# A change to a kernel

A Trainium2 kernel in raw Bass. Each change is traced through the code before it is run; then its result is given, and at the end why.

## The inputs

From the reference program:

~~~python
D_MODEL = 1024
BATCH = 1
SEQ = 1024
DEPTH = 2
DEC_BATCH = 8
DEC_SEQ = 4
PAST_LEN = 512
PAGE_SIZE = 128
N_MIXERS = 2
N_A_LAYERS = (DEPTH + 1) // 2
N_B_LAYERS = DEPTH // 2
N_HEADS = 8
HEAD_DIM = D_MODEL // N_HEADS
N_KV_HEADS = 2
GROUP = N_HEADS // N_KV_HEADS
IDX_HEADS = 8
IDX_DIM = 64
TOPK_MAX = 256
Q_BLOCK = 128
POOL_WINDOWS = (2, 4, 8, 16)
N_POOL_GROUPS = len(POOL_WINDOWS)
POOL_GROUP_DIM = D_MODEL // N_POOL_GROUPS
POOL_STATE = max(POOL_WINDOWS) - 1
D_FF = 4 * D_MODEL
RMS_EPS = 1e-6
Q_W = N_HEADS * HEAD_DIM
KV_W = N_KV_HEADS * HEAD_DIM
QI_W = IDX_HEADS * IDX_DIM
PROJ_SPLITS = (Q_W, Q_W + KV_W, Q_W + 2 * KV_W, Q_W + 2 * KV_W + QI_W, Q_W + 2 * KV_W + QI_W + IDX_DIM)
D_PROJ = Q_W + 2 * KV_W + QI_W + IDX_DIM + IDX_HEADS
kernel_name = 'dsa_pool_hybrid_step'
_drawn_inputs = setup_inputs
def setup_inputs(seed: int = 0) -> dict:
    key = jax.random.key(seed)
    ks = jax.random.split(key, 24)
    f32 = jnp.float32
    n_pages = PAST_LEN // PAGE_SIZE
    n_used = DEC_BATCH * n_pages
    n_pool = n_used + n_used // 4
    def nrm(k, shape, s):
        return jax.random.normal(k, shape, f32) * s
    page_table = jax.random.permutation(ks[6], n_pool)[:n_used].reshape(DEC_BATCH, n_pages).astype(jnp.int32)
    return {
        'x_prompt': nrm(ks[0], (BATCH, SEQ, D_MODEL), 1.0),
        'x_sample': nrm(ks[1], (DEC_BATCH, DEC_SEQ, D_MODEL), 1.0),
        'cache_k': nrm(ks[2], (N_A_LAYERS, n_pool, PAGE_SIZE, N_KV_HEADS, HEAD_DIM), 1.0),
        'cache_v': nrm(ks[3], (N_A_LAYERS, n_pool, PAGE_SIZE, N_KV_HEADS, HEAD_DIM), 1.0),
        'cache_kidx': nrm(ks[4], (N_A_LAYERS, n_pool, PAGE_SIZE, IDX_DIM), 1.0),
        'state_pool': nrm(ks[5], (N_B_LAYERS, DEC_BATCH, POOL_STATE, D_MODEL), 1.0),
        'page_table': page_table,
        'c_prompt': nrm(ks[7], (BATCH, D_MODEL), 1.0),
        'c_sample': nrm(ks[8], (DEC_BATCH, D_MODEL), 1.0),
        'norm_mix_g': 1.0 + nrm(ks[9], (DEPTH, D_MODEL), 0.05),
        'norm_ffn_g': 1.0 + nrm(ks[10], (DEPTH, D_MODEL), 0.05),
        'w_mod': nrm(ks[11], (DEPTH, D_MODEL, 6 * D_MODEL), 0.5 * D_MODEL ** -0.5),
        'b_mod': nrm(ks[12], (DEPTH, 6 * D_MODEL), 0.02),
        'dsa_w_in': nrm(ks[13], (N_A_LAYERS, D_MODEL, D_PROJ), D_MODEL ** -0.5),
        'dsa_w_o': nrm(ks[14], (N_A_LAYERS, N_HEADS * HEAD_DIM, D_MODEL), (N_HEADS * HEAD_DIM) ** -0.5),
        'pool_w': nrm(ks[15], (N_B_LAYERS, N_POOL_GROUPS, POOL_GROUP_DIM, POOL_GROUP_DIM), POOL_GROUP_DIM ** -0.5),
        'pool_scale': 1.0 + nrm(ks[16], (N_B_LAYERS, D_MODEL), 0.1),
        'w_up': nrm(ks[17], (DEPTH, D_MODEL, D_FF), D_MODEL ** -0.5),
        'w_down': nrm(ks[18], (DEPTH, D_FF, D_MODEL), D_FF ** -0.5),
        'final_norm_g': 1.0 + nrm(ks[19], (D_MODEL,), 0.05),
    }
def setup_inputs(seed=0):
    import zlib
    import numpy as np
    out = dict(_drawn_inputs(seed))
    spreads = {}
    factors = {}
    for name, (base, spread) in spreads.items():
        noise = np.random.default_rng([zlib.crc32(name.encode()), seed]).standard_normal(out[name].shape)
        drawn = base * np.exp(spread * noise) if base else spread * noise
        out[name] = __import__('jax').numpy.asarray(drawn.astype(out[name].dtype))
    for name, factor in factors.items():
        out[name] = (out[name] * factor).astype(out[name].dtype)
    return out
~~~

## The kernel

This version passes the check below. Parts that the changes do not touch are left out, as marked.

~~~python
from contextlib import ExitStack
import numpy as np
import concourse.bass as bass
from concourse import mybir
ALU = mybir.AluOpType
ACT = mybir.ActivationFunctionType
F32 = mybir.dt.float32
F32R = mybir.dt.float32r
I32 = mybir.dt.int32
D = 1024
SEQ = 1024
NB = 8
DT = 4
# ... lines 14 to 16 left out
HEADS = 8
# ... lines 18 to 21 left out
ID = 64
# ... lines 23 to 26 left out
P = 128
KT8 = D // P
NS = NB * DT
ROWS = SEQ + NS
NC = 3
CW = ROWS // NC
LASTP = SEQ - 2 * CW
TILES = SEQ // P
# ... lines 35 to 46 left out
LATE, EARLY = slice(0, 4), slice(4, 7)
LATE_V, LATE_A, EARLY_A, EARLY_V = [0, 1], [2, 3], [4, 5], 6
SIGNED = slice(2, 6)
# ... lines 50 to 59 left out
G_O = G_IN + 3 * N_IN
G_POOL = G_O + 24
H2 = ROWS // 2
HQ = H2 // 2
KH = KT8 // 2
# ... lines 65 to 71 stand in the diff
C_ID, C_CM, C_ONE, C_EH, C_SEL, C_RB, C_CMS, C_INV = 0, 128, 256, 260, 388, 452, 708, 712
C_K = C_INV + 64
C_1 = C_K + 35
C_FOLD = C_1 + P
C_ALL = C_FOLD + 9
# ... lines 77 to 112 left out
        past = (past_b[:, None] == new_b[None, :]) & (past_s[:, None] >= PS + 1 + new_t[None, :] - w)
# ... lines 114 to 118 left out
def hybrid_step(nc, x_prompt, x_sample, cache_k, cache_v, cache_kidx, state_pool, page_table, c_prompt, c_sample,
# ... lines 120 to 122 left out
    with ctx:
        top = [(nc.sbuf_base + 63) // 64 * 64]
        def at(name, shape, dt, offset):
            assert offset + 4 * int(np.prod(shape[1:])) <= nc.sbuf_usable_end, name
            return nc.alloc_sbuf_tensor_at(name, shape, dt, offset=offset)
# ... lines 128 to 133 left out
            def put(name, shape, dt=F32):
                offset = here[0]
                here[0] = (offset + 4 * int(np.prod(shape[1:])) + 31) // 32 * 32
                return at(name, shape, dt, offset)
# ... lines 138 to 164 left out
        put = region(r1)
# ... lines 166 to 175 left out
        put = region(s1)
# ... lines 177 to 184 left out
        h1 = ts.manual_sbuf_range[1]
        hrow = at("hrow", [P, 2, SEQ], F32, h1)
        put = region(h1 + 8 * CW * NC)
        band = put("band", [P, B_ALL])
        hrow_p = at("hrow_p", [PS, D], F32, hrow.manual_sbuf_range[0])
        srow = put("srow", [NB * PS, D])
        hrow_s = at("hrow_s", [P, D], F32, hlo.manual_sbuf_range[0] + 7 * 4 * ROWS)
        root_sb = at("root_sb", [P, SEQ], F32, hlo.manual_sbuf_range[0] + 5 * 4 * ROWS)
        tt2 = at("tt2", [P, 2, SEQ], F32, diag.manual_sbuf_range[0])
        assert tt2.manual_sbuf_range[1] <= tt.manual_sbuf_range[1]
        xb = x.manual_sbuf_range[0]
        ops = x.manual_sbuf_range[1]
        put = region(xb)
        c1, c5, u2 = (put(name, [P, H2]) for name in ("c1", "c5", "u2"))
# ... lines 199 to 207 stand in the diff
        ohi = [at(f"ohi_{i}", [P, KH, H2], F32R, ops + 2 * OPB * i + OPB) for i in range(7)]
        out7 = [at(f"out7_{i}", [P, KH, H2], F32, ops + OPB * (6 + i)) for i in range(7)]
        raw_a21_0 = at("raw_a21_0", [P, KH, KH * P], F32, ops + OPB * (6 + 3))
        sq2 = at("sq2", [P, 4, H2], F32, ops + OPB * 13)
        x12 = at("x12", [P, KH, H2], F32, ops + OPB * 13)
        put = region(ops + OPB * 12)
# ... lines 214 to 216 left out
        assert norm2[3].manual_sbuf_range[1] <= ops + OPB * 13
        rb = ops + OPB * 14
# ... lines 219 to 221 left out
        r32 = [at(f"r32_{i}", [P, KH, P], F32, ring_base(i)) for i in range(12)]
        rlo = [at(f"rlo_{i}", [P, KH, P], F32R, ring_base(i)) for i in range(12)]
        rhi = [at(f"rhi_{i}", [P, KH, P], F32R, ring_base(i) + WB) for i in range(12)]
        d_base = [rb + 8 * WB, rb, rb + 16 * WB]
        d32 = [at(f"d32_{i}", [P, KH, KH * P], F32, d_base[i]) for i in range(3)]
        dlo = [at(f"dlo_{i}", [P, KH, KH * P], F32R, d_base[i]) for i in range(3)]
# ... lines 228 to 230 left out
        put = region(r1)
        yrow = put("yrow", [P, 4, D])
        put = region(x.manual_sbuf_range[0])
# ... lines 234 to 248 left out
        put = region(s1)
# ... lines 250 to 252 left out
        put = region(s1)
# ... lines 254 to 263 left out
        put = region(qi.manual_sbuf_range[0])
# ... lines 265 to 267 left out
        put = region(r1)
# ... lines 269 to 275 left out
        put = region(kts.manual_sbuf_range[0])
# ... lines 277 to 280 left out
        put = region(r1)
# ... lines 282 to 315 left out
        vchain, pchain = sem("vchain"), sem("pchain")
        vt_t, vr_done, kiwi_moved = sem("vt_t"), sem("vr_done"), sem("kiwi_moved")
        out_st = sem("out_st")
        krow_t, krow_done, krow_wi = sem("krow_t"), sem("krow_done"), sem("krow_wi")
# ... lines 320 to 326 left out
        a_counted, v_counted, cnt_zero = sem("a_counted"), sem("v_counted"), sem("cnt_zero")
# ... lines 328 to 417 left out
        def load_unit(sp, u, dst, src, first=False):
# ... lines 419 to 421 left out
            sp.dma_start(dst, src).then_inc(raw_in[u % 2], 16)
# ... lines 423 to 429 left out
        def split_unit_lo(pool, u, slot):
            pool.wait_ge(hi_ready, u + 1)
            pool.tensor_tensor(wlo[:, slot, :], wraw[:, slot, :], whi[:, slot, :], ALU.subtract).then_inc(lo_ready, 1)
# ... lines 433 to 454 left out
        def residual(dve, g, c, d, layer, gate, ps=None):
            dve.wait_ge(down_ready, g + 1)
            dve.wait_ge(down_empty, g)
            ps = bank(3 + c) if ps is None else ps
# ... lines 459 to 482 left out
        def square(act, n, d, c):
            src = x[:, d, c * CW:(c + 1) * CW]
            if d == 0:
                act.activation(acc[:, c, :], src, ACT.Square).then_inc(acc_first, 1)
# ... lines 487 to 490 left out
            act.activation(sq[:, i % 4, :], src, ACT.Square).then_inc(sq_ready, 1)
# ... lines 492 to 544 left out
        def sample_scaled(dve, n, layer, shift, dst):
# ... lines 546 to 548 left out
            for t in range(DT):
                src = four(ts[:])[:, :, :, t]
# ... lines 551 to 575 left out
        def split_rows_vector(dve, n, layer, shift):
            def lower(i):
# ... lines 578 to 581 left out
                dve.scalar_tensor_tensor(out=hlo[:, d, r], in0=tt[:, i % 4, 0:w],
                                         scalar=mod[:, layer, shift + d, 0:1], in1=hhi[:, d, r],
                                         op0=ALU.add, op1=ALU.subtract).then_inc(lo_done, 1)
            norm_diagonals(dve, n)
            for i in range(24):
                if i == 16:
                    sample_scaled(dve, n, layer, shift, ts[:]).then_inc(t_ready, 1)
                    dve.wait_ge(hh_ready, 17)
                    dve.tensor_tensor(hlo[:, :, SEQ:ROWS], ts[:], hhi[:, :, SEQ:ROWS],
                                      ALU.subtract).then_inc(hs_done, 1)
# ... lines 592 to 601 left out
        with nc.Block() as block:
            @block.sync
            def _(sp):
# ... lines 605 to 611 left out
                def load_x(i):
                    if i >= 4:
                        sp.wait_ge(xt_ready, i - 3)
                    src = x_prompt[0, i * P:(i + 1) * P, :] if i < TILES else x_sample.rearrange("b t d -> (b t) d")
                    sp.dma_start(xrow[0:src.shape[0], i % 4, :], src).then_inc(xrow_in[i % 4], 16)
# ... lines 617 to 620 left out
                for i, src in enumerate((norm_mix_g, norm_ffn_g)):
                    sp.dma_start(vrow[16 * i:16 * i + 16, 0, :],
                                 src.rearrange("l (a b) -> (l a) b", b=P)).then_inc(vrow_in, 16)
# ... lines 624 to 864 left out
        with nc.Block() as block:
# ... lines 866 to 1035 left out
            def _(dve):
# ... lines 1037 to 1049 left out
                def index_queries(odd):
                    for h in range(odd, IH, 2):
                        src = qit[:, h // 2, :] if odd else qi[0:ID, h // 2, SEQ:ROWS]
                        dve.tensor_copy(qis[:, :, h * DT:(h + 1) * DT],
                                        src.rearrange("p (b t) -> p b t", t=DT)).then_inc(qprep, 1)
                def weights_of(i):
                    dve.wait_ge(krow_done, i + 1)
                    dve.tensor_copy(wiq[:, i, :], krow[:, i, KW + ID:KW + ID + IH]).then_inc(krow_wi, 1)
# ... lines 1058 to 1060 left out
                for n, (t, h, c) in enumerate(logit_list):
# ... lines 1062 to 1064 left out
                    if h == 0 and c == 0:
                        dve.wait_ge(krow_wi, t + 1)
# ... lines 1067 to 1114 left out
        with nc.Block() as block:
# ... lines 1116 to 1234 left out
            def _(dve):
# ... lines 1236 to 1278 left out
                def count(m, col):
                    z = sel_scores(col)
                    if m:
                        dve.wait_ge(v_counted, m)
                    dve.tensor_scalar(junk_v[:, 0:z.shape[1]], z, cand_f[:, col:col + 1], None, ALU.is_lt, ALU.add,
                                      accum_out=cnt[:, col:col + 1]).then_inc(v_counted, 1)
                for n in range(BITS):
# ... lines 1286 to 1327 left out
                    dve.wait_ge(v_counted, 3 * n + 3)
                    dve.wait_ge(a_counted, 4 * n + 4)
                    late = update(n, LATE, cand_late)
# ... lines 1331 to 1377 left out
        with nc.Block() as block:
# ... lines 1379 to 1456 left out
            def _(dve):
# ... lines 1458 to 1496 left out
                for G in range(2):
                    dve.wait_ge(sres_t, G + 1)
                    for h in range(HEADS):
                        g = h // GROUP
                        src = bank(6 + G)[:, g * P:(g + 1) * P].rearrange("p (b h t) -> p h b t", h=HEADS, t=DT)
# ... lines 1502 to 1620 left out
        A11, A12, A21, A22 = range(4)
# ... lines 1622 to 1624 left out
        def lsem(signal, used, total):
            per_layer[signal.name] = total
            counted[signal.name] = used
            return signal
        DMA = 16
        a_in = [[lsem(s, n, DMA * GROUPS // 2) for s, n in pairs] for pairs in (
            [(s, 32) for s in mraw_in], [(mraw1_in[0], 224), (xrow_in[0], 48), (krow_t, 9), (kts_t, 16)])]
        x_first_st, x_rest_st = lsem(vn_in, 16, 2 * DMA), lsem(vs_st, 16, (KT8 - 2) * DMA)
        x_scaled, x_shifted, x_smp = lsem(sp_done, 2, 2 * KT8), lsem(sexp_done, 2, 2 * KT8), lsem(mk_done, 2, 1)
        x_t, x_hi, x_lo = lsem(sneg_done, 2, 4), lsem(spt_done, 4, 7), lsem(smask_done, 1, 7)
        a_sum = lsem(rec_done, 64, 4 * GROUPS)
        u_whi, u_wlo, u_mm = (lsem(s, n, 7 * GROUPS) for s, n in ((exp_done, 64), (prob_done, 64), (qk_ready, 64)))
        c1_done, c5_done, u2_done = (lsem(s, n, GROUPS) for s, n in ((p_copied, 96), (srows_done, 2), (kts_done, 8)))
        r12_done, r22_done, r11_done, r21_done = (lsem(s, n, GROUPS) for s, n in (
            (neg_done, 64), (pv_empty, 16), (kts1_done, 8), (kit_done, 8)))
        h_relu, h_done, h_t = lsem(lg_relu, 80, 3 * GROUPS), lsem(srelu_done, 2, 4 * GROUPS), lsem(lg_used, 80, 4 * GROUPS)
        sp_st = [lsem(s, n, DMA * GROUPS) for s, n in (
            (krow_st[0], 96), (krow_st[1], 64), (krow_st[2], 64), (krow_st[3], 64), (kir_in[0], 256), (kir_in[1], 256),
            (crow_in, 32))]
        da_in = [lsem(s, n, DMA * KBLOCKS) for s, n in (
            (xrow_in[1], 32), (xrow_in[2], 32), (xrow_in[3], 32), (pt_in, 16))]
        o_in = [lsem(s, n, DMA * len(range(i, UNITS, 3))) for i, (s, n) in enumerate((
            (kpg_in[0], 256), (kpg_in[1], 256), (qit_in, 16)))]
# ... lines 1648 to 1654 stand in the diff
        def ring(g, pos):
            return (7 * g + pos + 4) % 12
        def slot_free(g, pos):
            return 7 * g + pos - 11
        def load_up(sp, layer, g, w):
            kb, j = divmod(g, KH)
            m = 2 * KH * kb + j + (KH if w in (A21, A22) else 0)
            r = 0 if w in (A11, A21) else KH * P
            sp.dma_start(r32[ring(g, A_POS[w])][:], w_up[layer, r:r + KH * P, m * P:(m + 1) * P].rearrange(
                "(k p) c -> p k c", p=P)).then_inc(a_in[g % 2][w], 16)
        def load_first(sp, layer):
            for w in (A11, A21, A22, A12):
# ... lines 1667 to 1673 left out
        with nc.Block() as block:
# ... lines 1675 to 1723 left out
            def _(dve):
# ... lines 1725 to 1728 left out
                for i in range(24):
# ... lines 1730 to 1732 left out
                    dve.tensor_tensor(hlo[:, k, r], qt[:, k, r], hhi[:, k, r], ALU.subtract).then_inc(vlo, 1)
# ... lines 1734 to 1736 left out
        def mlp_block(layer):
            n_in, n_out = 2 * layer + 1, 2 * layer + 2
            SHIFT, SCALE, GATE = 24, 32, 40
            LAST = GROUPS - 1
            UL = UNITS - 7
            def past(signal, n):
                return signal, counted[signal.name] + layer * per_layer[signal.name] + n
            xs = nc.dram_tensor(f"x_spill{layer}", [P, KT8, ROWS], F32, kind="Internal").ap()
            hid = nc.dram_tensor(f"hid_spill{layer}", [UNITS, P, KH * H2], F32, kind="Internal").ap()
            def dbank(i):
                return pair[i % 4][:, :, 0:HQ]
            def two(a):
                return a.rearrange("p (q c) -> p q c", q=2)
            def flat(a):
# ... lines 1751 to 1762 stand in the diff
            def ring_place(i):
                return i - sum(f < i for f in FIRSTS)
            with nc.Block() as block:
                @block.sync
                def _(sp):
                    def spill(g, i, src):
                        kb, j = divmod(g, KH)
                        sp.dma_start(hid[7 * kb + i, :, j * H2:(j + 1) * H2], src).then_inc(sp_st[i], 16)
                    def spill_blocks(g):
                        sp.wait_ge(*past(h_done, 4 * g + 2))
                        spill(g, D_P3, sp7[:, I_B22, :])
                        sp.wait_ge(*past(h_t, 4 * g + 1))
                        spill(g, D_P7, sp7[:, I_T3, :])
                        sp.wait_ge(*past(h_done, 4 * g + 3))
                        spill(g, D_P1, sp7[:, I_B11, :])
                        sp.wait_ge(*past(h_t, 4 * g + 2))
                        spill(g, D_P5, sp7[:, I_T1, :])
                        sp.wait_ge(*past(h_t, 4 * g + 3))
                        spill(g, D_P6, sp7[:, I_T2, :])
# ... lines 1782 to 1786 left out
                    def load_ring(g, w):
# ... lines 1788 to 1790 left out
                        if free > 0:
                            sp.wait_ge(*past(u_mm, free))
                        load_up(sp, layer, g, w)
                    def load_operand(v):
                        kb, i = divmod(v, 7)
                        if v < 3:
                            sp.wait_ge(*past(u_mm, 7 * LAST + oslot(v) + 1))
                        else:
                            sp.wait_ge(*past(d_mm, 4 * (v - 2)))
                        sp.wait_ge(*past(sp_st[i], 16 * KH * (kb + 1)))
                        sp.dma_start(flat(o32[oslot(v)]), hid[v]).then_inc(o_in[v % 3], 16)
                    def load_down(kb, w, dst):
                        r = (2 * kb + (w in (A12, A22))) * KH * P
                        c = KH * P * (w in (A21, A22))
                        sp.dma_start(dst[:], w_down[layer, r:r + KH * P, c:c + KH * P].rearrange(
                            "(k p) c -> p k c", p=P)).then_inc(da_in[w], 16)
                    for d in range(2):
                        sp.dma_start(xs[:, d, :], x[:, d, :]).then_inc(x_first_st, 16)
                    load_ring(1, A11)
                    load_ring(1, A21)
                    for d in range(2, KT8):
                        sp.dma_start(xs[:, d, :], x[:, d, :]).then_inc(x_rest_st, 16)
                    for g in range(GROUPS):
                        load_ring(g + 1, A12)
                        if g:
                            spill_last(g - 1)
                        load_ring(g + 1, A22)
                        load_ring(g + 2, A11)
# ... lines 1819 to 1825 stand in the diff
                            sp.wait_ge(*past(u_mm, 7 * LAST + O_T3 + 1))
                            load_down(0, A21, raw_a21_0)
                        spill_blocks(g)
# ... lines 1829 to 1858 stand in the diff
                            else:
                                sp.dma_start(x[:, 0:KH, :], xs[:, 0:KH, :]).then_inc(x_early_in, 16)
                    if layer == 0:
                        sp.wait_ge(*past(d_mm, 4 * (UNITS - 1)))
                        sp.dma_start(srow[:], state_pool[0].rearrange("b s d -> (b s) d")).then_inc(srow_in, 16)
# ... lines 1864 to 1872 left out
                def _(act):
                    def up_hi(g, pos):
                        if g > LAST:
# ... lines 1876 to 1899 left out
                    def copy1(g):
                        act.wait_ge(*past(u_mm, 7 * g + 1))
# ... lines 1902 to 1907 left out
                        act.activation(two(c1[:]), dbank(3 * g), ACT.Copy).then_inc(c1_done, 1)
                    def copy5(g):
                        act.wait_ge(*past(u_mm, 7 * g + 2))
                        if g:
                            act.wait_ge(*past(r22_done, g))
                        act.activation(two(c5[:]), dbank(3 * g + 1), ACT.Copy).then_inc(c5_done, 1)
                    def copy_u2(g):
                        act.wait_ge(*past(u_mm, 7 * g + 3))
                        if g:
                            act.wait_ge(*past(r12_done, g))
                        act.activation(two(u2[:]), dbank(3 * g), ACT.Copy).then_inc(u2_done, 1)
# ... lines 1919 to 1923 left out
                    def last_squared(g):
                        a = sp7[:, I_B21, :]
                        act.wait_ge(*past(u_mm, 7 * g + 7))
                        act.wait_ge(*past(sp_st[D_P2], 16 * g))
                        act.wait_ge(*past(h_t, 4 * g))
                        act.activation(two(a), dbank(3 * g), ACT.Relu).then_inc(r21_done, 1)
                        act.wait_ge(*past(r21_done, g + 1))
# ... lines 1931 to 1938 stand in the diff
                            act.wait_ge(*past(d_sum, 4 * kb + {D_P7: 1, D_P5: 2, D_P6: 3, D_P3: 4}[i]))
                        if v < 3:
                            act.wait_ge(*past(u_mm, 7 * LAST + (0, 3, 7)[v] if v else 7 * (LAST - 1) + 6))
                        else:
                            act.wait_ge(*past(d_mm, 4 * (v - 2)))
                        act.activation(dhi[v % 3][:], src[:], ACT.Copy).then_inc(d_whi, 1)
# ... lines 1945 to 1995 left out
                    for i, (t, h) in enumerate(SQUARES):
                        src = x[:, t, h * H2:(h + 1) * H2]
                        act.wait_ge(*past(x_final, i + 1))
                        if i in FIRSTS:
                            act.wait_ge(*past(d_mm, 4 * (UNITS - 2)))
                            act.activation(acc2[:, h, :], src, ACT.Square).then_inc(sq2_first, 1)
                        else:
# ... lines 2003 to 2005 left out
                            act.activation(sq2[:, k % 4, :], src, ACT.Square).then_inc(sq2_ready, 1)
# ... lines 2007 to 2012 left out
                def _(pool):
                    for g in range(GROUPS):
                        for pos in range(7):
                            s = ring(g, pos)
                            pool.wait_ge(*past(u_whi, hi_count(g, pos)))
                            if pos == 0:
                                pool.wait_ge(*past(a_sum, 4 * g + 4))
# ... lines 2020 to 2028 stand in the diff
                                               ALU.subtract).then_inc(d_wlo, 1)
                    for i, (t, h) in enumerate(SQUARES):
                        if i in FIRSTS:
                            continue
# ... lines 2033 to 2038 left out
                def _(pe):
                    def product(out, w_hi, w_lo, b_hi, b_lo, c, fresh):
                        for q in range(2):
                            for k in range(KH):
                                for w, b in ((w_hi, b_hi), (w_hi, b_lo), (w_lo, b_hi)):
                                    last = pe.matmul(out[:, q, 0:HQ], w[:, k, c], b[:, k, q * HQ:(q + 1) * HQ],
                                                     start=(fresh and k == 0 and w is w_hi and b is b_hi),
                                                     stop=(k == KH - 1 and w is w_lo), skip_group_check=True)
                        return last
                    norm_spread(pe, n_in)
                    for g in range(GROUPS):
                        for pos in range(7):
# ... lines 2051 to 2067 left out
                            if pos == 5:
                                if g == 0:
                                    pe.wait_ge(*past(x_smp, 1))
                                else:
                                    pe.wait_ge(*past(r12_done, g))
                            if pos == 6:
                                pe.wait_ge(*past(r22_done, g + 1))
                            s = ring(g, pos)
                            b = 3 * g + (0, 1, 0, 1, 0, 2, 0)[pos]
                            product(pair[b % 4], rhi[s], rlo[s], ohi[pos], olo[pos], slice(0, P),
                                    pos in (0, 1, 5)).then_inc(u_mm, 1)
                    for u in range(UNITS):
                        for mp in range(KH):
# ... lines 2081 to 2085 left out
                            pe.wait_ge(*past(d_wlo, n + 1))
                            if n == 0:
                                pe.wait_ge(*past(r11_done, LAST))
                            elif n == 1:
                                pe.wait_ge(*past(r21_done, GROUPS))
                            elif n == 2:
                                pe.wait_ge(*past(r12_done, GROUPS))
                            elif n == 3:
                                pe.wait_ge(*past(r11_done, GROUPS))
                            else:
                                pe.wait_ge(*past(d_read, n - 3))
                            product(pair[n % 4], dhi[u % 3], dlo[u % 3], ohi[oslot(u)], olo[oslot(u)],
                                    slice(mp * P, (mp + 1) * P), True).then_inc(d_mm, 1)
# ... lines 2099 to 2105 left out
                def _(dve):
                    def weight_sums(g):
                        if g > LAST:
                            return
                        def free(pos):
                            if slot_free(g, pos) > 0:
                                dve.wait_ge(*past(u_mm, slot_free(g, pos)))
                        a11, s1, s2, s4, a21, a12, a22 = (r32[ring(g, pos)][:] for pos in range(7))
                        dve.wait_ge(*past(a_in[g % 2][A21], 16 * (g // 2 + 1)))
                        dve.wait_ge(*past(a_in[g % 2][A22], 16 * (g // 2 + 1)))
                        free(1)
                        dve.tensor_tensor(s1, a21, a22, ALU.add).then_inc(a_sum, 1)
                        dve.wait_ge(*past(a_in[g % 2][A11], 16 * (g // 2 + 1)))
                        free(2)
                        dve.wait_ge(*past(a_sum, 4 * g + 1))
                        dve.tensor_tensor(s2, s1, a11, ALU.subtract).then_inc(a_sum, 1)
                        dve.wait_ge(*past(a_in[g % 2][A12], 16 * (g // 2 + 1)))
                        free(3)
                        dve.wait_ge(*past(a_sum, 4 * g + 2))
                        dve.tensor_tensor(s4, a12, s2, ALU.subtract).then_inc(a_sum, 1)
                        dve.tensor_tensor(a21, a11, a21, ALU.subtract).then_inc(a_sum, 1)
# ... lines 2127 to 2135 left out
                    def samples():
# ... lines 2137 to 2139 left out
                        for t in range(DT):
                            src = four(ts2[:])[:, :, :, t]
# ... lines 2142 to 2151 left out
                    def x_lower(pos):
                        dve.wait_ge(*past(x_hi, pos + 1))
                        dve.tensor_tensor(olo[pos][:], o32[pos][:], ohi[pos][:], ALU.subtract).then_inc(x_lo, 1)
                    def x_sum(dst, a, b):
                        dve.tensor_tensor(dst[:], a[:], b[:], ALU.subtract).then_inc(x_t, 1)
                    def read12(g):
                        dve.wait_ge(*past(u_mm, 7 * g + 4))
# ... lines 2159 to 2161 left out
                        dve.tensor_tensor(two(b12[:]), dbank(3 * g + 1), two(u2[:]), ALU.add).then_inc(r12_done, 1)
                    def read22(g):
                        dve.wait_ge(*past(u_mm, 7 * g + 5))
                        dve.wait_ge(*past(c5_done, g + 1))
                        dve.wait_ge(*past(sp_st[D_P3], 16 * g))
                        dve.tensor_tensor(two(sp7[:, I_B22, :]), dbank(3 * g), two(c5[:]), ALU.add).then_inc(r22_done, 1)
                    def read11(g):
                        dve.wait_ge(*past(u_mm, 7 * g + 6))
                        dve.wait_ge(*past(c1_done, g + 1))
                        dve.wait_ge(*past(sp_st[D_P1], 16 * g))
                        dve.tensor_tensor(two(sp7[:, I_B11, :]), dbank(3 * g + 2), two(c1[:]), ALU.add
                                          ).then_inc(r11_done, 1)
                    def hidden_sums(g):
                        b11, t3, t1, t4, t2, b22, b21 = (sp7[:, i, :] for i in range(7))
                        dve.wait_ge(*past(h_done, 4 * g + 2))
                        dve.wait_ge(*past(sp_st[D_P7], 16 * g))
                        dve.tensor_tensor(t3, b22, b12[:], ALU.subtract).then_inc(h_t, 1)
                        dve.wait_ge(*past(h_done, 4 * g + 3))
                        dve.wait_ge(*past(sp_st[D_P5], 16 * g))
                        dve.tensor_tensor(t1, b12[:], b11, ALU.subtract).then_inc(h_t, 1)
                        dve.wait_ge(*past(h_t, 4 * g + 2))
                        dve.wait_ge(*past(sp_st[D_P6], 16 * g))
                        dve.tensor_tensor(t2, b22, t1, ALU.subtract).then_inc(h_t, 1)
                    def hidden_last(g):
                        dve.wait_ge(*past(h_done, 4 * g + 4))
                        dve.wait_ge(*past(h_t, 4 * g + 3))
# ... lines 2188 to 2239 stand in the diff
                    def gate(d):
                        return mod[:, layer, GATE + d, 0:1]
                    def add_gated(d, cols, src):
                        a = x[:, d, cols]
                        return dve.scalar_tensor_tensor(out=a, in0=src, scalar=gate(d), in1=a, op0=ALU.mult,
                                                        op1=ALU.add)
                    def sample_end(d, mp, src):
                        tmp = gated2[:, d, :]
                        chain(dve, dve.tensor_tensor(tmp.rearrange("p (b t) -> p b t", t=DT),
                                                     src[:, mp, SEQ - H2:H2].rearrange("p (b t) -> p b t", t=DT),
                                                     mod[:, layer, GATE + d, 1:9].unsqueeze(2).to_broadcast([P, NB, DT]),
# ... lines 2251 to 2277 stand in the diff
                    norm_diagonals(dve, n_in)
                    weight_sums(0)
                    for i in range(8):
                        scaled(i)
                    samples()
# ... lines 2283 to 2308 left out
                    for g in range(1, GROUPS):
                        hidden_last(g - 1)
                        read12(g)
                        weight_sums(g + 1)
                        read22(g)
                        if g == LAST:
                            operand_lo(0)
# ... lines 2316 to 2367 stand in the diff
                            last_p2(mp - 1)
                    last_p2(KH - 1)
        mlp_block(0)
        def pooled_in(d):
# ... lines 2372 to 2374 left out
        with nc.Block() as block:
# ... lines 2376 to 2516 left out
            def _(dve):
                def lower(d):
                    dve.wait_ge(pooled_hi, d + 1)
                    dve.tensor_tensor(hlo[:, d, 0:SEQ], pooled_in(d), hhi[:, d, 0:SEQ], ALU.subtract).then_inc(vlo, 1)
# ... lines 2521 to 2534 left out
                for s in range(1, KT8 + 2):
# ... lines 2536 to 2542 left out
                    if s == 3:
                        dve.wait_ge(spooled_hi, 1)
                        dve.tensor_tensor(hlo[:, :, SEQ:ROWS], bank(4)[:, 0:KT8 * NS].rearrange("p (k c) -> p k c", k=KT8),
                                          hhi[:, :, SEQ:ROWS], ALU.subtract).then_inc(spooled_lo, 1)
# ... lines 2547 to 2647 left out
~~~

## The check

Each version is built for the chip and then run in the instruction-level simulator with its race detector on. The run must end, and the outputs must be finite and agree with the reference within bounds. A version can fail by a data race, a semaphore race, a deadlock, NaN or inf, wrong values, a read of memory that it has not written, or a refusal by the build. The simulator fills memory that was never written with NaN and refuses most reads of bytes that still belong to an earlier tile.

## Change 1, to the kernel above

~~~diff
--- before.py
+++ after.py
@@ -65,7 +65,7 @@
 GROUPS = 4 * D // (2 * P)
 KBLOCKS = GROUPS // KH
 I_B11, I_T3, I_T1, I_T4, I_T2, I_B22, I_B21 = range(7)
-D_P1, D_P7, D_P5, D_P4, D_P6, D_P3, D_P2 = range(7)
+D_P1, D_P7, D_P6, D_P5, D_P4, D_P3, D_P2 = range(7)
 O_B11, O_T1, O_T2, O_B22, O_T3, O_B21, O_T4 = range(7)
 HI_TURN = [0, 5, 6, 1, 2, 3, 4]
 UNITS = 7 * KBLOCKS
@@ -199,9 +199,10 @@
         sp7 = put("sp7", [P, 7, H2])
         b12 = put("b12", [P, H2])
         put = region(xb)
-        raw_a12, raw_a22, raw_a21, raw_a11 = (put(name, [P, KH, KH * P]) for name in (
-            "raw_a12", "raw_a22", "raw_a21", "raw_a11"))
-        assert b12.manual_sbuf_range[1] <= raw_a11.manual_sbuf_range[0] and raw_a11.manual_sbuf_range[1] <= ops
+        raw_a11, raw_a12, raw_a22, raw_a21 = (put(name, [P, KH, KH * P]) for name in (
+            "raw_a11", "raw_a12", "raw_a22", "raw_a21"))
+        raw_a11_0 = at("raw_a11_0", [P, KH, KH * P], F32, raw_a21.manual_sbuf_range[0])
+        assert b12.manual_sbuf_range[1] <= raw_a11_0.manual_sbuf_range[0] and raw_a11_0.manual_sbuf_range[1] <= ops
         OPB = 4 * KH * H2
         o32 = [at(f"o32_{i}", [P, KH, H2], F32, ops + 2 * OPB * i) for i in range(7)]
         olo = [at(f"olo_{i}", [P, KH, H2], F32R, ops + 2 * OPB * i) for i in range(7)]
@@ -1648,7 +1649,7 @@
         d_sum = lsem(qprep, 11, 4 * KBLOCKS)
         d_whi, d_ohi, d_olo = (lsem(s, n, UNITS) for s, n in ((a_counted, 124), (q_upper, 12), (q_rest, 12)))
         d_wlo, d_mm = lsem(pchain, 18, KH * UNITS), lsem(pv_ready, 16, KH * UNITS)
-        d_read, d_pre = lsem(v_counted, 93, KH * (UNITS - 1)), lsem(krow_wi, 8, 3 * KH)
+        d_read, d_pre = lsem(v_counted, 93, KH * (UNITS - 1)), lsem(krow_wi, 8, KH)
         x_late_in, x_early_in = lsem(mraw1_in[1], 208, DMA), lsem(mraw1_in[2], 208, DMA)
         x_final = lsem(wsel_done, 2, 2 * KT8)
         sq2_first, sq2_ready, sq2_used = lsem(sem("sq2_first"), 0, 2), lsem(krow_done, 9, 14), lsem(sem("sq2_used"), 0, 14)
@@ -1751,12 +1752,18 @@
                 return a.rearrange("p k c -> p (k c)")
             def hi_count(g, pos):
                 return 7 * g + HI_TURN.index(pos) + 1
+            def raw11(kb):
+                return raw_a11_0 if kb == 0 else raw_a11
             def raw21(kb):
                 return raw_a21_0 if kb == 0 else raw_a21
+            def down_source(v):
+                kb, i = divmod(v, 7)
+                return {D_P1: raw11(kb), D_P7: d32[v % 3], D_P6: d32[v % 3], D_P5: raw21(kb), D_P4: raw_a22,
+                        D_P3: raw11(kb), D_P2: raw_a12}[i]
             def oslot(v):
                 return (O_T1, O_T2, O_B11)[v % 3]
             def square_turn():
-                late = [(KH + mp, 0) for mp in range(KH)] + [(KH + mp, 1) for mp in range(KH)]
+                late = [(KH + mp, 1) for mp in range(KH)] + [(KH + mp, 0) for mp in range(KH)]
                 return late + [(0, 1), (1, 1), (0, 0), (2, 1), (1, 0), (3, 1), (2, 0), (3, 0)]
             SQUARES = square_turn()
             FIRSTS = [SQUARES.index((KH, h)) for h in range(2)]
@@ -1819,7 +1826,7 @@
                         if g == 2:
                             sp.wait_ge(*past(x_scaled, 16))
                             sp.wait_ge(*past(x_rest_st, 16 * (KT8 - 2)))
-                            load_down(0, A11, raw_a11)
+                            load_down(0, A11, raw_a11_0)
                         if g == LAST:
                             load_operand(0)
                             load_operand(1)
@@ -1829,30 +1836,30 @@
                         load_ring(g + 2, A21)
                     load_operand(2)
                     spill_last(LAST)
-                    for i in (D_P1, D_P7, D_P5, D_P4, D_P6):
+                    for i in (D_P6, D_P3, D_P2):
                         sp.wait_ge(*past(sp_st[i], 16 * GROUPS))
                     load_down(0, A22, raw_a22)
+                    for i in (D_P1, D_P7, D_P5, D_P4):
+                        sp.wait_ge(*past(sp_st[i], 16 * GROUPS))
+                    load_down(0, A12, raw_a12)
+                    sp.wait_ge(*past(r12_done, GROUPS))
+                    sp.wait_ge(*past(r22_done, GROUPS))
                     sp.wait_ge(*past(r11_done, GROUPS))
-                    sp.wait_ge(*past(r22_done, GROUPS))
-                    load_down(0, A12, raw_a12)
-                    sp.wait_ge(*past(sp_st[D_P3], 16 * GROUPS))
-                    sp.wait_ge(*past(sp_st[D_P2], 16 * GROUPS))
                     for u in range(1, UNITS):
                         kb, i = divmod(u, 7)
                         if u + 2 < UNITS:
                             load_operand(u + 2)
                         if i == D_P5:
-                            sp.wait_ge(*past(d_sum, 4 * kb + 3))
+                            sp.wait_ge(*past(d_wlo, 4 * (7 * kb + D_P4) + 4))
                             if kb < KBLOCKS - 1:
-                                load_down(kb + 1, A11, raw_a11)
-                                load_down(kb + 1, A21, raw_a21)
+                                load_down(kb + 1, A22, raw_a22)
                             else:
                                 sp.dma_start(x[:, KH:KT8, :], xs[:, KH:KT8, :]).then_inc(x_late_in, 16)
                         if i == D_P4 and kb < KBLOCKS - 1:
-                            sp.wait_ge(*past(d_sum, 4 * kb + 4))
-                            sp.wait_ge(*past(d_wlo, 4 * (7 * kb + D_P6) + 4))
-                            load_down(kb + 1, A22, raw_a22)
-                        if i == D_P6:
+                            sp.wait_ge(*past(d_wlo, 4 * (7 * kb + D_P3) + 4))
+                            load_down(kb + 1, A11, raw_a11)
+                            load_down(kb + 1, A21, raw_a21)
+                        if i == D_P3:
                             sp.wait_ge(*past(d_wlo, 4 * (7 * kb + D_P2) + 4))
                             if kb < KBLOCKS - 1:
                                 load_down(kb + 1, A12, raw_a12)
@@ -1931,8 +1938,7 @@
                         act.activation(a, a, ACT.Square).then_inc(h_done, 1)
                     def down_hi(v):
                         kb, i = divmod(v, 7)
-                        src = {D_P1: raw_a11, D_P7: d32[v % 3], D_P5: raw21(kb), D_P4: raw_a22, D_P6: raw_a22,
-                               D_P3: d32[v % 3], D_P2: raw_a12}[i]
+                        src = down_source(v)
                         if i in (D_P1, D_P4, D_P2):
                             act.wait_ge(*past(da_in[{D_P1: A11, D_P4: A22, D_P2: A12}[i]], 16 * (kb + 1)))
                         else:
@@ -2020,9 +2026,10 @@
                             pool.tensor_tensor(rlo[s][:], r32[s][:], rhi[s][:], ALU.subtract).then_inc(u_wlo, 1)
                     for v in range(UNITS):
                         kb, i = divmod(v, 7)
-                        src = {D_P1: raw_a11, D_P7: d32[v % 3], D_P5: raw21(kb), D_P4: raw_a22, D_P6: raw_a22,
-                               D_P3: d32[v % 3], D_P2: raw_a12}[i]
+                        src = down_source(v)
                         pool.wait_ge(*past(d_whi, v + 1))
+                        if i == D_P6:
+                            pool.wait_ge(*past(d_sum, 4 * kb + 4))
                         for mp in range(KH):
                             c = slice(mp * P, (mp + 1) * P)
                             pool.tensor_tensor(dlo[v % 3][:, :, c], src[:, :, c], dhi[v % 3][:, :, c],
@@ -2188,52 +2195,54 @@
                         dve.wait_ge(*past(sp_st[D_P4], 16 * g))
                         dve.tensor_tensor(sp7[:, I_T4, :], sp7[:, I_B21, :], sp7[:, I_T2, :], ALU.subtract
                                           ).then_inc(h_t, 1)
-                    def down_sum(v):
-                        kb, i = divmod(v, 7)
-                        if v >= UNITS or i not in (D_P7, D_P5, D_P6, D_P3):
-                            return
-                        a21 = raw21(kb)
-                        if i == D_P7:
-                            dve.wait_ge(*past(da_in[A11], 16 * (kb + 1)))
-                            dve.wait_ge(*past(da_in[A21], 16 * (kb + 1)))
-                        if i == D_P5:
-                            dve.wait_ge(*past(da_in[A22], 16 * (kb + 1)))
-                        if i == D_P6:
-                            dve.wait_ge(*past(d_sum, 4 * kb + 2))
-                            dve.wait_ge(*past(d_wlo, 4 * (7 * kb + D_P4) + 4))
-                        if i == D_P3:
-                            dve.wait_ge(*past(d_sum, 4 * kb + 3))
-                            dve.wait_ge(*past(da_in[A12], 16 * (kb + 1)))
-                        if i in (D_P7, D_P3):
-                            if v == 1:
-                                dve.wait_ge(*past(u_mm, 7 * LAST + 3))
-                            else:
-                                dve.wait_ge(*past(d_mm, 4 * (v - 2)))
-                        if i == D_P7:
-                            ins = dve.tensor_tensor(d32[v % 3][:], raw_a11[:], a21[:], ALU.subtract)
-                        elif i == D_P5:
-                            ins = dve.tensor_tensor(a21[:], a21[:], raw_a22[:], ALU.add)
-                        elif i == D_P6:
-                            ins = dve.tensor_tensor(raw_a22[:], a21[:], raw_a11[:], ALU.subtract)
+                    def down_sum3(kb):
+                        v = 7 * kb + D_P7
+                        dve.wait_ge(*past(da_in[A11], 16 * (kb + 1)))
+                        dve.wait_ge(*past(da_in[A21], 16 * (kb + 1)))
+                        if kb:
+                            dve.wait_ge(*past(d_mm, 4 * (v - 2)))
                         else:
-                            ins = dve.tensor_tensor(d32[v % 3][:], raw_a12[:], raw_a22[:], ALU.subtract)
-                        ins.then_inc(d_sum, 1)
+                            dve.wait_ge(*past(u_mm, 7 * LAST + 3))
+                        dve.tensor_tensor(d32[v % 3][:], raw11(kb)[:], raw21(kb)[:], ALU.subtract).then_inc(d_sum, 1)
+                    def down_sum1(kb):
+                        dve.wait_ge(*past(da_in[A22], 16 * (kb + 1)))
+                        dve.tensor_tensor(raw21(kb)[:], raw21(kb)[:], raw_a22[:], ALU.add).then_inc(d_sum, 1)
+                    def down_sum2(kb):
+                        v = 7 * kb + D_P6
+                        dve.wait_ge(*past(d_sum, 4 * kb + 2))
+                        if kb:
+                            dve.wait_ge(*past(d_mm, 4 * (v - 2)))
+                        else:
+                            dve.wait_ge(*past(u_mm, 7 * GROUPS))
+                        dve.tensor_tensor(d32[v % 3][:], raw21(kb)[:], raw11(kb)[:], ALU.subtract).then_inc(d_sum, 1)
+                    def down_sum4(kb):
+                        v = 7 * kb + D_P6
+                        dve.wait_ge(*past(d_sum, 4 * kb + 3))
+                        dve.wait_ge(*past(da_in[A12], 16 * (kb + 1)))
+                        dve.wait_ge(*past(d_wlo, 4 * (7 * kb + D_P1) + 4))
+                        dve.tensor_tensor(raw11(kb)[:], raw_a12[:], d32[v % 3][:], ALU.subtract).then_inc(d_sum, 1)
                     def operand_lo(v):
                         if v >= UNITS:
                             return
                         dve.wait_ge(*past(d_ohi, v + 1))
                         s = oslot(v)
                         dve.tensor_tensor(olo[s][:], o32[s][:], ohi[s][:], ALU.subtract).then_inc(d_olo, 1)
-                    def drain(u, mp):
-                        kb, i = divmod(u, 7)
+                    def drain(u, mp, i=None, more=None):
+                        kb, unit = divmod(u, 7)
                         n = KH * u + mp
-                        a = two(out7[i][:, mp, :])
                         dve.wait_ge(*past(d_mm, n + 1))
+                        a = two(out7[unit if i is None else i][:, mp, :])
                         if kb == 0:
+                            if unit == D_P5:
+                                dve.wait_ge(*past(d_wlo, 4 * D_P5 + 4))
                             dve.tensor_copy(a, dbank(n)).then_inc(d_read, 1)
-                        else:
-                            dve.wait_ge(*past(d_read, n - 4 * 7 + 1))
-                            dve.tensor_tensor(a, a, dbank(n), ALU.add).then_inc(d_read, 1)
+                            return
+                        dve.wait_ge(*past(d_read, n - 4 * 7 + 1))
+                        ins = dve.tensor_tensor(a, a, dbank(n), ALU.add)
+                        if more is not None:
+                            a = two(out7[more][:, mp, :])
+                            ins = dve.tensor_tensor(a, a, dbank(n), ALU.add)
+                        ins.then_inc(d_read, 1)
                     def add_out(i, j, ready):
                         dve.wait_ge(*past(d_read, ready))
                         chain(dve, dve.tensor_tensor(out7[i][:], out7[i][:], out7[j][:], ALU.add), "v", vchain)
@@ -2251,27 +2260,16 @@
                                                      ALU.mult), "v", vchain)
                         a = x[:, d, SEQ:ROWS]
                         dve.tensor_tensor(a, a, tmp, ALU.add).then_inc(x_final, 1)
-                    def last_p6(mp):
-                        d, n = KH + mp, KH * (UL + D_P6) + mp
-                        dve.wait_ge(*past(d_mm, n + 1))
-                        dve.wait_ge(*past(d_pre, 2 * KH))
-                        ps = dbank(n)
-                        a = two(x[:, d, 0:H2])
-                        dve.scalar_tensor_tensor(out=a, in0=ps, scalar=gate(d), in1=a, op0=ALU.mult,
-                                                 op1=ALU.add).then_inc(x_final, 1)
-                        add_gated(d, slice(H2, H2 + HQ), ps[:, 0, :])
-                        add_gated(d, slice(H2 + HQ, SEQ), ps[:, 1, 0:SEQ - H2 - HQ])
-                        a = out7[D_P5][:, mp, SEQ - H2:H2]
-                        dve.tensor_tensor(a, a, ps[:, 1, SEQ - H2 - HQ:HQ], ALU.add)
-                        a = two(out7[D_P3][:, mp, :])
-                        dve.tensor_tensor(a, a, ps, ALU.add).then_inc(d_read, 1)
+                    def last_p5(mp):
+                        add_gated(KH + mp, slice(H2, SEQ), out7[D_P5][:, mp, 0:SEQ - H2])
+                        sample_end(KH + mp, mp, out7[D_P5])
                     def last_p3(mp):
                         add_gated(mp, slice(H2, SEQ), out7[D_P3][:, mp, 0:SEQ - H2])
                         sample_end(mp, mp, out7[D_P3])
                     def last_p2(mp):
                         n = KH * (UL + D_P2) + mp
                         dve.wait_ge(*past(d_mm, n + 1))
-                        dve.wait_ge(*past(d_pre, 3 * KH))
+                        dve.wait_ge(*past(d_pre, KH))
                         a = two(x[:, mp, 0:H2])
                         dve.scalar_tensor_tensor(out=a, in0=dbank(n), scalar=gate(mp), in1=a, op0=ALU.mult,
                                                  op1=ALU.add).then_inc(x_final, 1)
@@ -2316,52 +2314,76 @@
                         read11(g)
                         hidden_sums(g)
                     hidden_last(LAST)
-                    down_sum(1)
+                    down_sum3(0)
                     drain(0, 0)
                     operand_lo(1)
                     for mp in range(1, KH):
                         drain(0, mp)
-                    down_sum(2)
+                    down_sum1(0)
+                    down_sum2(0)
+                    down_sum4(0)
                     for u in range(1, UL + D_P6):
-                        down_sum(u + 2)
-                        for mp in range(KH):
-                            drain(u, mp)
-                            if mp == 0:
-                                operand_lo(u + 1)
-                            if (u, mp) == (UL + D_P7, 1):
-                                add_out(D_P2, D_P1, KH * (UL + D_P1 + 1))
-                            if (u, mp) == (UL + D_P7, 2):
-                                add_out(D_P1, D_P6, KH * (UL + D_P1 + 1))
-                            if (u, mp) == (UL + D_P5, 0):
-                                add_out(D_P7, D_P1, KH * (UL + D_P7 + 1))
-                            if (u, mp) == (UL + D_P5, 1):
-                                add_out(D_P3, D_P1, KH * (UL + D_P1 + 1))
-                            if (u, mp) == (UL + D_P5, 2):
-                                add_out(D_P4, D_P7, KH * (UL + D_P7 + 1))
-                            if (u, mp) == (UL + D_P4, 0):
-                                add_out(D_P3, D_P5, KH * (UL + D_P5 + 1))
-                            if (u, mp) == (UL + D_P4, 1):
-                                add_out(D_P5, D_P7, KH * (UL + D_P5 + 1))
-                    dve.wait_ge(*past(x_late_in, 16))
+                        kb, i = divmod(u, 7)
+                        if i == D_P2:
+                            down_sum3(kb + 1)
+                        if i == D_P1:
+                            down_sum2(kb)
+                        drain(u, 0)
+                        if i == D_P2:
+                            down_sum1(kb + 1)
+                        if i == D_P1:
+                            down_sum4(kb)
+                        if i in (D_P2, D_P1):
+                            drain(u, 1)
+                            operand_lo(u + 1)
+                        else:
+                            operand_lo(u + 1)
+                            drain(u, 1)
+                        if u == UL + D_P7:
+                            add_out(D_P2, D_P1, KH * (UL + D_P7))
+                        drain(u, 2)
+                        if u == UL + D_P7:
+                            add_out(D_P1, D_P6, KH * (UL + D_P7))
+                        drain(u, 3)
+                    u = UL + D_P6
                     for mp in range(KH):
-                        add_gated(KH + mp, slice(H2, SEQ), out7[D_P5][:, mp, 0:SEQ - H2]).then_inc(d_pre, 1)
-                    dve.wait_ge(*past(d_read, KH * (UL + D_P4 + 1)))
+                        drain(u, mp, D_P1)
+                        if mp == 0:
+                            operand_lo(u + 1)
+                        if mp == 1:
+                            add_out(D_P3, D_P5, KH * u)
+                    u = UL + D_P5
+                    add_out(D_P7, D_P1, KH * u)
                     for mp in range(KH):
-                        add_gated(KH + mp, slice(0, H2), out7[D_P4][:, mp, :]).then_inc(d_pre, 1)
+                        drain(u, mp, D_P5, D_P3)
+                        if mp == 0:
+                            operand_lo(u + 1)
+                        if mp == 1:
+                            add_out(D_P3, D_P1, KH * u)
+                    u = UL + D_P4
+                    add_out(D_P5, D_P7, KH * u)
                     for mp in range(KH):
-                        last_p6(mp)
+                        drain(u, mp)
                         if mp == 0:
-                            operand_lo(UL + D_P3)
+                            operand_lo(u + 1)
+                        if mp == 1:
+                            add_out(D_P4, D_P7, KH * u)
+                        if mp >= 2:
+                            dve.wait_ge(*past(x_late_in, 16))
+                            last_p5(mp - 2)
+                    u = UL + D_P3
+                    last_p5(2)
+                    last_p5(3)
                     for mp in range(KH):
-                        dve.wait_ge(*past(d_read, KH * (UL + D_P3)))
-                        drain(UL + D_P3, mp)
+                        drain(u, mp)
                         if mp == 0:
-                            operand_lo(UL + D_P2)
-                        sample_end(KH + mp, mp, out7[D_P5])
+                            operand_lo(u + 1)
+                        dve.wait_ge(*past(d_read, KH * u))
+                        add_gated(KH + mp, slice(0, H2), out7[D_P4][:, mp, :]).then_inc(x_final, 1)
                     dve.wait_ge(*past(x_early_in, 16))
                     for mp in range(KH):
                         add_gated(mp, slice(0, H2), out7[D_P2][:, mp, :]).then_inc(d_pre, 1)
-                    dve.wait_ge(*past(d_read, KH * (UL + D_P3 + 1)))
+                    dve.wait_ge(*past(d_read, KH * (u + 1)))
                     for mp in range(KH):
                         last_p3(mp)
                         if mp:
~~~

### Trace

1. The hunks, in order.
- `D_P*`: P6 moves from index 4 to 2, P5 to 3, P4 stays 4's neighbour at index 4. `sp_st`, `hid` rows and `out7` are indexed by these names.
- Raw weights: `raw_a11, raw_a12, raw_a22, raw_a21` from `xb`, plus `raw_a11_0` aliasing `raw_a21`.
- `d_pre` total drops from 3*KH to KH.
- New `raw11` and `down_source`; `square_turn` swaps the late halves.
- Sync: `load_down` targets and waits are reordered, `x` reloads included.
- Act and Pool: source table; Pool gains a `d_sum` wait for P6.
- DVE: `down_sum` becomes four functions; `drain` gains `i` and `more`; `last_p6` is removed, `last_p5` added.
- DVE tail: units `UL + D_P6` onward are written out again with moved `add_out` calls.

2. Constants. `GROUPS` = 4*1024/256 = 16, `KH` = 4, `KBLOCKS` = 4, `UNITS` = 28, `UL` = 21. Last block: P1=21, P7=22, P6=23, P5=24, P4=25, P3=26, P2=27. Step 1 misspoke on P4: it moves from 3 to 4.

3. Space. `H2` = 528, so one row is 2112 bytes. From `xb`: c1 0, c5 2112, u2 4224, sp7 6336 to 21120, b12 to 23232. Each raw is 8192 bytes: a11 0, a12 8192, a22 16384, a21 (and `raw_a11_0`) 24576 to 32768. `x` ends at 33792. Both assertions hold.

4. Does the first load of `raw_a22` overwrite live hidden data? It covers T2's tail, B22, B21 and b12. The sync queue waits `sp_st` of P6, P3 and P2. b12 is read by t3 and t1, and `spill_blocks` waits `h_t` 4g+3 before spilling P6. T4 also reads B21 and T2; its spill is in `spill_last`, whose body is left out. P4 is not spilled in `spill_blocks`, and a spill of T4 needs `h_t` 4g+4. The printed lines show no conflict, but this one rests partly on an unseen body.

5. `raw_a12` covers B11's tail, T3, T1, T4 and T2's start; the waits name P1, P7, P5, P4, with P6 already waited. `raw_a11` covers c1, c5, u2 and B11, first loaded at u=4 after `r12_done`, `r22_done` and `r11_done` reach GROUPS. Closed.

6. Reloads per block. At u=7kb+3 A22 is reloaded after `d_wlo` of P4; its last readers are sum1 and P4. At u=7kb+4 A11 and A21 follow `d_wlo` of P3, after P5 and P3 have read. That also frees `raw_a11_0`, under `raw_a21`, for kb=1. At u=7kb+5 A12 follows `d_wlo` of P2. The late half of `x` (16896 up) overlies only a22 and a21, both finished by P4; the early half waits for P2. Closed.

7. The sums. `d_sum` order per block is P7, P5, P6, P3 with values 1 to 4, matching the act table. For kb=1: sum3 runs at u=6, waits `d_mm` 24 for slot 8%3=2, last used by unit 5. sum2 runs at u=7, waits `d_mm` 28, slot 0, last used by unit 6. sum4 reads that `d32` slot, which Pool overwrites in place as `dlo`; Pool waits `d_sum` 4kb+4 for P6. sum4 overwrites `raw11` after `d_wlo` of P1; sum3 and sum2 read it earlier on DVE, and sum4 waits `d_sum` 4kb+3. `raw_a22` is no longer overwritten, so P4 may read it directly. Closed.

8. Can sum4 hang? At u=7 DVE waits A12, loaded at sync's u=5 after `d_wlo` of unit 6. Act's unit 6 needs `d_mm` 16, unit 3 finished. `d_wlo` of unit 7 does not wait for sum4. No cycle appears; act's interleaving with `operand_hi` is left out, but sum2 stands at the DVE position the old P5 sum had.

9. `raw_a21_0` lies on `out7_3`, now P5's accumulator. The first drain of P5 waits `d_wlo` 4*3+4 = 16, so unit 3's readers are finished. Closed.

10. Last block, algebra. P2+=P1 and P1+=P6 partial in unit 22; unit 23 drains into P1, so P1 holds P1+P6. P7+=P1; P5 drains into P5 and P3; P5+=P7; P4+=P7; P3 gets P5 partial, the P5 remainder, P1 and P3. The four outputs are P1+P2, P1+P6+P7+P4, P1+P6+P5+P3 and P1+P6+P7+P5, the same sets as before. Values agree if order holds.

11. Order in units 21 to 23. `add_out(D_P2, D_P1, KH * (UL + D_P7))` waits `d_read` 88, all of unit 21. In unit 23, `add_out(D_P3, D_P5, KH * u)` waits 92; unit 23's drains write only `out7[D_P1]`. `chain` must wait for its own increment, because `sample_end` reads `tmp` straight after it. Closed.

12. Unit 24. `drain(u, mp, D_P5, D_P3)` has n = 96+mp and ends with the add into `out7[D_P3][:, mp, :]` and `ins.then_inc(d_read, 1)`. mp=0 brings `d_read` to 97, mp=1 to 98. Then at mp=1: `add_out(D_P3, D_P1, KH * u)`. Its ready value is 4*24 = 96, and it reads and writes all of `out7[D_P3]`, columns mp=0 and mp=1 included. Is the mp=1 write, the DVE instruction immediately in front, waited for?

13. Waits between: `drain(u,1)` waits `d_mm` 98 and `d_read` 70; `operand_lo` waits `d_ohi`. PE's product 97 waits only `d_read` 94, so `d_mm` gives no such order. `add_out` itself waits 96, already met before unit 24's first drain. Nothing waits for 98. The Trainium skill's VectorE page says the pipeline drain does not make a same-engine read-after-write safe: a following op can read stale data without a semaphore. The kernel itself spends waits on this exact kind of dependence, for example `dve.wait_ge(*past(d_read, n - 4 * 7 + 1))` before re-reading its accumulator. The suspicion stands.

14. Unit 25 repeats it. `drain(u, mp)` writes `out7[D_P4][:, mp, :]` for mp=0 and 1, `d_read` 101 and 102; then `add_out(D_P4, D_P7, KH * u)` waits only 100 and reads all of `out7[D_P4]`. In the old placement no `add_out` operand was written by the unit being drained at that point.

15. Remaining places. `add_out(D_P5, D_P7, KH * u)` waits 100, covering all of unit 24. `last_p5` reads `out7[D_P5]` after that chain. The late half-0 gated add waits 104. `last_p2` waits `d_pre` KH, matching its four increments. The late order of `SQUARES` matches the `x_final` order.

16. Weighing. Slots, reloads and algebra hold as far as printed. The certain fault is in layer 0, unit 24: an unwaited VectorE read-after-write on `out7[D_P3]`, followed by the same on `out7[D_P4]`. It needs no particular schedule, since no semaphore orders the pair. The forecast is that the race detector reports the first pair.

Verdict before the run: it fails with a data race (chance of passing: 5 in 100).

### Result

The version failed with a data race.

~~~text
RaceCondition: Single-core race (core 0)
READ(out7_5_138) without proper synchronization with prior op WRITE(out7_5_138) which is DVE instruction #1462, but this READ is only synchronized with DVE instructions through #1460.
Prior Instruction I-19083 : DVE TensorTensor out=[dt.float32@out7_5_138_set:[[2112, 128], [1, 528]]] in=[dt.float32@out7_5_138_set:[[2112, 128], [1, 528]], dt.float32@pair0_set:[[1024, 128], [512, 2], [1, 264]]] op=AluOpType.add  update:S[v_counted]++1
Current Instruction I-19091 : DVE TensorTensor wait:S[v_counted]>=189 out=[dt.float32@out7_5_138_set:[[2112, 128], [1, 2112]]] in=[dt.float32@out7_5_138_set:[[2112, 128], [1, 2112]], dt.float32@out7_0_133_set:[[2112, 128], [1, 2112]]] op=AluOpType.add  update:S[vchain]++1
~~~

## Trying a fix

Step 12 found this. `out7_5_138` is `out7[D_P3]`; 189 = 93 + 96, `add_out(D_P3, D_P1, KH * u)` in unit 24. #1462 is a drain's second add. Through mp=1 the count is 98, so `KH * u + 2` is due, likewise in step 14's unit 25.

~~~diff
--- before.py
+++ after.py
@@ -2360,5 +2360,5 @@
                             operand_lo(u + 1)
                         if mp == 1:
-                            add_out(D_P3, D_P1, KH * u)
+                            add_out(D_P3, D_P1, KH * u + 2)
                     u = UL + D_P4
                     add_out(D_P5, D_P7, KH * u)
@@ -2368,5 +2368,5 @@
                             operand_lo(u + 1)
                         if mp == 1:
-                            add_out(D_P4, D_P7, KH * u)
+                            add_out(D_P4, D_P7, KH * u + 2)
                         if mp >= 2:
                             dve.wait_ge(*past(x_late_in, 16))
~~~

Waits for 98 and 102 cover both drains already issued in units 24 and 25, and DVE has issued those increments earlier, so neither wait can deadlock. The drains for mp=2 and mp=3 follow each chained sum. No count total or space changes. The remaining risk is a hidden second fault: the left-out consumers of `FIRSTS`, whose half order turned round, and the place of `gated2`, now written earlier. Chance of passing: 77 in 100.

The patched version passed the check.

The run confirms that the waits for 98 and 102 satisfy the race detector and that the outputs agree; the patched version was not run on a chip. It cures the fault and gives up no part of the change. Unit 25's edit was not tested alone, though the same arithmetic calls for it. The forecast's doubts about the consumers of `FIRSTS` and the place of `gated2` rested on left-out lines, and no fault showed there.

## Why change 1 failed

The rule is the race detector's: a same-engine read must be synchronized with the earlier write. Before the change, each `add_out` of the last block waited for whole units already drained, and its operands were not being drained at that point.

Chip harm is unclear. The Trainium skill's VectorE page reports that one intervening DVE op removed the stale read, and three instructions stand between the reported pair. Mp=1's write is directly in front, but its columns are read only after mp=0's 528. That case was not run on a chip.

The trace in hindsight. The forecast was right. Step 12 decided it, by setting the ready value against the counts of the unit's own writes. It ends on the mp=1 write "immediately in front", and step 13 on that write's count; the message names mp=0's, whose columns step 12 had included too.

Step 1's "P4 stays 4's neighbour at index 4" is false: P4 moves from 3 to 4, as step 2 corrected.

Step 4 rested on the left-out body of `spill_last`, step 8 on left-out act lines, and steps 11 and 15 on the left-out body of `chain`. The patched version, which keeps the reloads, settles those doubts for the simulator. Step 14's second fault was real in the code, and the patched version repairs it; no message reports it.

To carry over. When accumulator adds are moved among drains, compare each add's wait value with the increments of every earlier drain that writes its operands, including those in the unit being drained, even when all run on VectorE.
